# A change to a kernel

A Trainium2 kernel in Tile. Each change is traced through the code before it is run; then its result is given, and at the end why.

## The inputs

From the reference program:

~~~python
D_MODEL = 2048
BATCH = 1
SEQ = 256
DEPTH = 1
HEAD_DIM = D_MODEL // 16
FOX_HEADS = 6
SWA_HEADS = 6
SWA_KV_HEADS = 2
MEM_HEADS = 4
MEM_LEN = 256
WINDOW = 128
Q_BLOCK = 128
D_FF = 5632
EPS = 1e-6
NEG_INF = -1e30
FOX_W = FOX_HEADS * HEAD_DIM
SWA_Q_W = SWA_HEADS * HEAD_DIM
SWA_KV_W = SWA_KV_HEADS * HEAD_DIM
MEM_W = MEM_HEADS * HEAD_DIM
MIX_WIDTH = FOX_W + SWA_Q_W + MEM_W
IN_SPLITS = [FOX_W, FOX_W, FOX_W, FOX_HEADS, SWA_Q_W, SWA_KV_W, SWA_KV_W, MEM_W]
IN_WIDTH = int(sum(IN_SPLITS))
IN_CUTS = [int(c) for c in np.cumsum(IN_SPLITS)[:-1]]
kernel_name = "hybrid_fox_swa_memory_macaron"
_drawn_inputs = setup_inputs
def setup_inputs(seed: int = 0) -> dict:
    key = jax.random.key(seed)
    ks = jax.random.split(key, 32)
    f32 = jnp.float32
    def w(k, shape, fan_in):
        return jax.random.normal(k, shape, f32) * (fan_in ** -0.5)
    def gain(k, shape):
        return 1.0 + 0.02 * jax.random.normal(k, shape, f32)
    L = DEPTH
    return {
        "x": jax.random.normal(ks[0], (BATCH, SEQ, D_MODEL), f32),
        "mem": jax.random.normal(ks[1], (BATCH, MEM_LEN, D_MODEL), f32),
        "ffn1_norm": gain(ks[2], (L, D_MODEL)),
        "ffn1_gate": w(ks[3], (L, D_MODEL, D_FF), D_MODEL),
        "ffn1_up": w(ks[4], (L, D_MODEL, D_FF), D_MODEL),
        "ffn1_down": w(ks[5], (L, D_FF, D_MODEL), D_FF),
        "mix_norm": gain(ks[6], (L, D_MODEL)),
        "mem_norm": gain(ks[7], (L, D_MODEL)),
        "w_in": w(ks[8], (L, D_MODEL, IN_WIDTH), D_MODEL),
        "forget_bias": jax.random.uniform(ks[9], (L, FOX_HEADS), f32, 1.0, 4.0),
        "w_mem_k": w(ks[10], (L, D_MODEL, MEM_W), D_MODEL),
        "w_mem_v": w(ks[11], (L, D_MODEL, MEM_W), D_MODEL),
        "fox_q_gain": gain(ks[12], (L, HEAD_DIM)),
        "fox_k_gain": gain(ks[13], (L, HEAD_DIM)),
        "swa_q_gain": gain(ks[14], (L, HEAD_DIM)),
        "swa_k_gain": gain(ks[15], (L, HEAD_DIM)),
        "swa_sinks": jax.random.normal(ks[16], (L, SWA_HEADS), f32),
        "mem_q_gain": gain(ks[17], (L, HEAD_DIM)),
        "mem_k_gain": gain(ks[18], (L, HEAD_DIM)),
        "w_out": w(ks[19], (L, MIX_WIDTH, D_MODEL), MIX_WIDTH),
        "ffn2_norm": gain(ks[20], (L, D_MODEL)),
        "ffn2_gate": w(ks[21], (L, D_MODEL, D_FF), D_MODEL),
        "ffn2_up": w(ks[22], (L, D_MODEL, D_FF), D_MODEL),
        "ffn2_down": w(ks[23], (L, D_FF, D_MODEL), D_FF),
    }
def setup_inputs(seed=0):
    import zlib
    import numpy as np
    out = dict(_drawn_inputs(seed))
    spreads = {}
    factors = {'ffn1_norm': 6.214,
     'mix_norm': 6.513,
     'mem_norm': 8.0,
     'fox_q_gain': 8.0,
     'fox_k_gain': 8.0,
     'swa_q_gain': 8.0,
     'swa_k_gain': 8.0,
     'swa_sinks': 103.597,
     'mem_q_gain': 8.0,
     'mem_k_gain': 8.0,
     'ffn2_norm': 7.552}
    for name, (base, spread) in spreads.items():
        noise = np.random.default_rng([zlib.crc32(name.encode()), seed]).standard_normal(out[name].shape)
        drawn = base * np.exp(spread * noise) if base else spread * noise
        out[name] = __import__('jax').numpy.asarray(drawn.astype(out[name].dtype))
    for name, factor in factors.items():
        out[name] = (out[name] * factor).astype(out[name].dtype)
    return out
~~~

## The kernel

This version passes the check below.

~~~python
from contextlib import ExitStack
import concourse.bass as bass
import concourse.tile as tile
from concourse import mybir
from concourse.masks import make_identity
from concourse._compat import with_exitstack
F32 = mybir.dt.float32
F32R = mybir.dt.float32r
I32 = mybir.dt.int32
AF = mybir.ActivationFunctionType
ALU = mybir.AluOpType
AX = mybir.AxisListType
PSUM = bass.MemoryType.PSUM
P = 128
D = 2048
NK = D // P
SEQ = 256
NT = SEQ // P
DFF = 5632
NF = DFF // P
HD = 128
NEG = -1e30
EPS = 1e-6
KB = 2
RSQRT_SEED = float(0x5F3759DF)
FOX_Q, FOX_K, FOX_V, FOX_F = 0, 768, 1536, 2304
SWA_Q, SWA_K, SWA_V, MEM_Q = 2310, 3078, 3334, 3590
class Lanes:
    def __init__(self):
        self.queue, self.free, self.lane, self.done = [], [], [None, None], set()
    def put(self, name, make, needs=()):
        self.queue.append((name, make, needs))
    def run(self, name, gen):
        self.free.append([name, gen, 0])
    def _step(self, item):
        item[2] -= 1
        if item[2] > 0:
            return True
        try:
            item[2] = next(item[1])
            return True
        except StopIteration:
            self.done.add(item[0])
            return False
    def tick(self):
        self.free = [i for i in self.free if self._step(i)]
        started = False
        for n in range(2):
            if self.lane[n] is None and not started:
                for q in self.queue:
                    if all(d in self.done for d in q[2]):
                        self.queue.remove(q)
                        self.lane[n] = [q[0], q[1](f"l{n}"), 0]
                        started = True
                        break
            if self.lane[n] is not None and not self._step(self.lane[n]):
                self.lane[n] = None
    def finish(self, *names):
        while not all(n in self.done for n in names):
            self.tick()
@with_exitstack
def hybrid_layer(ctx, tc, x, mem, ffn1_norm, ffn1_gate, ffn1_up, ffn1_down, mix_norm, mem_norm,
                 w_in, forget_bias, w_mem_k, w_mem_v, fox_q_gain, fox_k_gain, swa_q_gain,
                 swa_k_gain, swa_sinks, mem_q_gain, mem_k_gain, w_out, ffn2_norm, ffn2_gate,
                 ffn2_up, ffn2_down, out):
    nc = tc.nc
    x, mem, out = x[0], mem[0], out[0]
    gate1, up1, down1 = ffn1_gate[0], ffn1_up[0], ffn1_down[0]
    gate2, up2, down2 = ffn2_gate[0], ffn2_up[0], ffn2_down[0]
    w_in, w_mem_k, w_mem_v, w_out = w_in[0], w_mem_k[0], w_mem_v[0], w_out[0]
    cpool = ctx.enter_context(tc.tile_pool(name="const", bufs=1))
    r1 = ctx.enter_context(tc.tile_pool(name="r1", bufs=1))
    wpool = ctx.enter_context(tc.tile_pool(name="w", bufs=2))
    small = ctx.enter_context(tc.tile_pool(name="small", bufs=3))
    shift = ctx.enter_context(tc.tile_pool(name="shift", bufs=1))
    shift.tile([P, 8], F32, name="shift")
    ps = ctx.enter_context(tc.tile_pool(name="ps", bufs=1, space=PSUM))
    dpool = ctx.enter_context(tc.tile_pool(name="scratch", bufs=1, space=bass.MemoryType.DRAM))
    def psum(tag, name):
        return ps.tile([P, 2, 512], F32, tag=tag, bufs=2 if tag == "acc" else 1, name=name)
    lanes = Lanes()
    XLOAD = {}
    opening = ExitStack()
    opening.enter_context(tc.manual_schedule())
    x_sb = cpool.tile([P, NT, D], F32, name="x_sb")
    xv = x.rearrange("(t p) d -> p t d", p=P)
    graw1 = cpool.tile([NK, P], F32, name="graw1")
    def load_x(queue, k0, nk):
        cols = slice(k0 * P, (k0 + nk) * P)
        queue.dma_start(x_sb[:, :, cols], xv[:, :, cols])
    load_x(nc.sync, 0, 2)
    nc.scalar.dma_start(graw1, ffn1_norm[0].rearrange("(k p) -> k p", p=P))
    load_x(nc.scalar, 2, 2)
    first_w = [wpool.tile([P, KB, 512], F32, tag="raw", bufs=4, name=f"first_w{i}") for i in range(2)]
    for k in range(2 * KB):
        nc.sync.dma_start(first_w[k // KB][:, k % KB, :], gate1[k * P:(k + 1) * P, 0:512])
    load_x(nc.sync, 4, 2)
    ident = cpool.tile([P, P], F32, name="ident")
    make_identity(nc, ident)
    ones = cpool.tile([P, P], F32, name="ones")
    nc.gpsimd.memset(ones, 1.0)
    warm = cpool.tile([P, 1], F32, name="warm")
    nc.scalar.activation(warm, ones[:, 0:1], AF.Silu)
    gT = cpool.tile([P, 4 * NK + 6], F32, name="gT")
    idle = psum("l1", "idle")
    for _ in range(10):
        nc.tensor.transpose(idle[:, 0, 0:P], ident, ident)
    gps = psum("l1", "gps1")
    nc.tensor.transpose(gps[:, 0, 0:NK], graw1, ident[0:NK, 0:NK])
    nc.vector.tensor_copy(gT[:, 0:NK], gps[:, 0, 0:NK])
    G_FFN1, G_MIX, G_MEM, G_FFN2, G_HEAD = 0, 16, 32, 48, 64
    NG = 3 * NK + 6
    graw = cpool.tile([NG, P], F32, name="graw")
    bias6 = cpool.tile([P, 6], F32, name="bias6")
    sink6 = cpool.tile([P, 6], F32, name="sink6")
    nsink6 = cpool.tile([P, 6], F32, name="nsink6")
    tri3 = cpool.tile([P, 3 * P], F32, name="tri3")
    tri = tri3[:, 0:P]
    cmask = cpool.tile([P, 3 * P], F32, name="cmask")
    dist = cpool.tile([P, 3 * P], F32, name="dist")
    def constants(tag):
        for i, g in enumerate((mix_norm, mem_norm, ffn2_norm)):
            nc.gpsimd.dma_start(graw[i * NK:(i + 1) * NK, :], g[0].rearrange("(k p) -> k p", p=P))
        for i, g in enumerate((fox_q_gain, fox_k_gain, swa_q_gain, swa_k_gain, mem_q_gain, mem_k_gain)):
            nc.gpsimd.dma_start(graw[3 * NK + i:3 * NK + i + 1, :], g)
        nc.gpsimd.dma_start(bias6, forget_bias.to_broadcast([P, 6]))
        nc.gpsimd.dma_start(sink6, swa_sinks.to_broadcast([P, 6]))
        nc.gpsimd.memset(tri3, 1.0)
        for i in range(2):
            nc.gpsimd.affine_select(out=tri3[:, i * P:(i + 1) * P], in_=tri3[:, i * P:(i + 1) * P],
                                    compare_op=ALU.is_ge, fill=0.0, base=0, pattern=[[1, P]],
                                    channel_multiplier=-1)
        nc.gpsimd.memset(cmask, 0.0)
        for i in (0, 2):
            nc.gpsimd.affine_select(out=cmask[:, i * P:(i + 1) * P], in_=cmask[:, i * P:(i + 1) * P],
                                    compare_op=ALU.is_ge, fill=NEG, base=0, pattern=[[-1, P]],
                                    channel_multiplier=1)
        nc.gpsimd.iota(dist[:, 0:P], pattern=[[-1, P]], base=0, channel_multiplier=1,
                       allow_small_or_imprecise_dtypes=True)
        nc.gpsimd.iota(dist[:, P:3 * P], pattern=[[-1, 2 * P]], base=P, channel_multiplier=1,
                       allow_small_or_imprecise_dtypes=True)
        for i, (base, mult, step) in enumerate(((0, 1, -1), (-1, -1, 1), (0, 1, -1))):
            nc.gpsimd.affine_select(out=dist[:, i * P:(i + 1) * P], in_=dist[:, i * P:(i + 1) * P],
                                    compare_op=ALU.is_ge, fill=1e33, base=base, pattern=[[step, P]],
                                    channel_multiplier=mult)
        yield 4
        gp = psum(tag, "gps")
        nc.tensor.transpose(gp[:, 0, 0:NG], graw, ident[0:NG, 0:NG])
        yield 1
        nc.vector.tensor_copy(gT[:, NK:NK + NG], gp[:, 0, 0:NG])
        for i in (0, 2, 4):
            nc.vector.tensor_scalar(out=gT[:, 64 + i:65 + i], in0=gT[:, 64 + i:65 + i],
                                    scalar1=float(HD) ** -0.5, scalar2=None, op0=ALU.mult)
        tc.keep_in_program_order(
            nc.vector.tensor_scalar(out=nsink6, in0=sink6, scalar1=-1.0, scalar2=None, op0=ALU.mult))
    def rsqrt(ss, n, inv, name):
        v = small.tile([P, 16], F32, tag="rs_v", name=f"v_{name}")[:, :n]
        t = small.tile([P, 16], I32, tag="rs_t", name=f"t_{name}")[:, :n]
        y = small.tile([P, 16], I32, tag="rs_y", name=f"y_{name}")[:, :n]
        nc.vector.tensor_scalar(out=v, in0=ss, scalar1=inv, scalar2=EPS, op0=ALU.mult, op1=ALU.add)
        nc.vector.tensor_scalar(out=t, in0=v.bitcast(I32), scalar1=1, scalar2=None,
                                op0=ALU.logical_shift_right)
        nc.vector.tensor_scalar(out=y, in0=t, scalar1=-1.0, scalar2=RSQRT_SEED, op0=ALU.mult, op1=ALU.add)
        nc.vector.tensor_scalar(out=v, in0=v, scalar1=-0.5, scalar2=None, op0=ALU.mult)
        yf, tf = y.bitcast(F32), t.bitcast(F32)
        for _ in range(3):
            nc.vector.tensor_tensor(out=tf, in0=yf, in1=yf, op=ALU.mult)
            nc.vector.tensor_tensor(out=tf, in0=tf, in1=v, op=ALU.mult)
            nc.vector.scalar_tensor_tensor(out=yf, in0=tf, scalar=1.5, in1=yf, op0=ALU.add, op1=ALU.mult)
        return yf
    def load_w(w, k0, nk, c0, width, name):
        raw = wpool.tile([P, KB, 512], F32, tag="raw", bufs=4, name=f"raw_{name}")
        hi = wpool.tile([P, KB, 512], F32R, tag="hi", bufs=3, name=f"hi_{name}")
        lo = wpool.tile([P, KB, 512], F32R, tag="lo", bufs=3, name=f"lo_{name}")
        r, h, l = (t[:, :nk, :width] for t in (raw, hi, lo))
        nc.sync.dma_start(
            r, w[k0 * P:(k0 + nk) * P, c0:c0 + width].rearrange("(k p) c -> p k c", p=P))
        nc.scalar.copy(h, r)
        nc.vector.tensor_tensor(out=l, in0=r, in1=h.bitcast(F32), op=ALU.subtract)
        return h, l
    def split(dst_hi, dst_lo, src):
        nc.scalar.copy(dst_hi, src)
        nc.vector.tensor_tensor(out=dst_lo, in0=src, in1=dst_hi.bitcast(F32), op=ALU.subtract)
    def transpose_chunk(xT, src, k0, nk, g0, name, pause=1, hi_dve=False, tag2=None):
        def stages(tag):
            sv, dst = src(), xT()
            tp = psum(tag, f"tp_{name}").rearrange("p a b -> p (a b)").rearrange("p (k s) -> p k s", k=4)
            tv = [tp[:, k, :] for k in range(4)]
            if tag2 and nk > 1:
                tp2 = psum(tag2, f"tq_{name}")
                tp2 = tp2.rearrange("p a b -> p (a b)").rearrange("p (k s) -> p k s", k=4)
                tv = [(tp2 if k % 2 else tp)[:, k // 2, :] for k in range(4)]
            for k in range(nk):
                for t in range(NT):
                    nc.tensor.transpose(tv[k][:, t * P:(t + 1) * P], sv[:, t, k * P:(k + 1) * P], ident)
            if pause:
                yield pause
            for k in range(nk):
                g = gT[:, g0 + k0 + k:g0 + k0 + k + 1]
                if hi_dve:
                    nc.vector.tensor_scalar(out=dst[:, k0 + k, 0, :], in0=tv[k], scalar1=g, scalar2=None,
                                            op0=ALU.mult)
                else:
                    nc.scalar.activation(dst[:, k0 + k, 0, :], tv[k], AF.Copy, scale=g)
                nc.vector.scalar_tensor_tensor(out=dst[:, k0 + k, 1, :], in0=tv[k], scalar=g,
                                               in1=dst[:, k0 + k, 0, :].bitcast(F32), op0=ALU.mult,
                                               op1=ALU.subtract)
            yield 1
        return stages
    def quad_transposes(dst, src):
        sv = src.rearrange("p t (k b s) -> p b t k s", b=4, s=32)
        dv = dst.rearrange("p k (t a s) -> p a t k s", t=NT, s=32)
        for a in range(4):
            for b in range(4):
                tc.keep_in_program_order(
                    nc.vector.transpose(out=dv[32 * b:32 * b + 32, a], in_=sv[32 * a:32 * a + 32, b]))
                if b % 2:
                    yield 1
    def square_sums(ss, src, c):
        for t in range(NT):
            junk = small.tile([P, 512], F32, tag="junk", bufs=2, name="junk")
            tc.keep_in_program_order(
                nc.scalar.activation(junk, src[:, t, :], AF.Square, accum_out=ss[:, t, c:c + 1]))
    def row_rstd(ss, name):
        tot = small.tile([P, NT], F32, tag="rowtot", name=f"tot_{name}")
        nc.vector.tensor_reduce(out=tot, in_=ss, axis=AX.X, op=ALU.add)
        return rsqrt(tot, NT, 1.0 / D, name)
    def mm_rows(acc, aT, kt, wh, wl, first, last):
        w = wh.shape[-1]
        for t in range(NT):
            hi, lo = aT[:, kt, 0, t * P:(t + 1) * P], aT[:, kt, 1, t * P:(t + 1) * P]
            nc.tensor.matmul(acc[:, t, :w], hi, wh, start=first, stop=False)
            nc.tensor.matmul(acc[:, t, :w], hi, wl, start=False, stop=False)
            nc.tensor.matmul(acc[:, t, :w], lo, wh, start=False, stop=last)
    def project(acc, aT, w, c0, width, kts, nk_all, done, name, before=None):
        for k0, n in kts:
            k = k0
            while k < k0 + n:
                b = min(KB, k0 + n - k)
                if before:
                    before(k)
                wh, wl = load_w(w, k, b, c0, width, f"{name}_{k}")
                for j in range(b):
                    mm_rows(acc, aT, k + j, wh[:, j, :], wl[:, j, :], done == 0, done == nk_all - 1)
                    done += 1
                k += b
                lanes.tick()
        return done
    def project_end(acc, aT, w, c0, k0, n, name, landed):
        tiles = []
        for k in range(k0, k0 + n, KB):
            wh, wl = load_w(w, k, KB, c0, 512, f"{name}_{k}")
            tiles += [(wh[:, j, :], wl[:, j, :]) for j in range(KB)]
        for t in range(NT):
            for j, (wh, wl) in enumerate(tiles):
                hi, lo = (aT[:, k0 + j, i, t * P:(t + 1) * P] for i in range(2))
                nc.tensor.matmul(acc[:, t, :], hi, wh, start=False, stop=False)
                nc.tensor.matmul(acc[:, t, :], hi, wl, start=False, stop=False)
                nc.tensor.matmul(acc[:, t, :], lo, wh, start=False, stop=j == n - 1)
            for c, width in ((0, 256), (256, 256)) if t else ((0, 512),):
                landed(t, c, width)
        lanes.tick()
    def project_first(acc, aT, w, x_tiles, ordered, name):
        pairs = [[wpool.tile([P, KB, 512], F32R, tag=tag, bufs=3, name=f"{tag}_{name}_{2 * i}")
                  for tag in ("hi", "lo")] for i in range(2)]
        def split_one(k):
            h, l = (t[:, k % KB, :] for t in pairs[k // KB])
            split(h, l, first_w[k // KB][:, k % KB, :])
            return h, l
        def batch(k):
            if k in XLOAD:
                load_x(nc.sync, *XLOAD[k])
            return load_w(w, k, KB, 0, 512, f"{name}_{k}")
        x_tiles(0)
        wh, wl = split_one(0)
        x_tiles(1)
        for a, v in ((0, wh), (1, wh), (0, wl)):
            for t in range(NT):
                nc.tensor.matmul(acc[:, t, :], aT[:, 0, a, t * P:(t + 1) * P], v, start=a == 0 and v is wh,
                                 stop=False)
        one = split_one(1)
        x_tiles(2)
        mm_rows(acc, aT, 1, *one, False, False)
        lanes.tick()
        two, three = split_one(2), split_one(3)
        mm_rows(acc, aT, 2, *two, False, False)
        nxt = batch(4)
        x_tiles(4)
        mm_rows(acc, aT, 3, *three, False, False)
        lanes.tick()
        for k in range(4, NK, KB):
            (wh, wl), nxt = nxt, batch(k + KB) if k + KB < NK else None
            if k == 6:
                ordered()
            x_tiles(k + KB)
            for j in range(KB):
                mm_rows(acc, aT, k + j, wh[:, j, :], wl[:, j, :], False, k + j == NK - 1)
            lanes.tick()
    def ffn(xT, before, first, stats, wg, wu, wd, after, last, name):
        with tc.tile_pool(name=f"h_{name}", bufs=1, reuse_waits="tile") as hpool, \
                tc.tile_pool(name=f"ht_{name}", bufs=2, reuse_waits="tile") as htmp:
            hT = hpool.tile([P, NF, 2, SEQ], F32R, name=f"hT_{name}")
            def transpose_h(j, h):
                raw = htmp.tile([P, 4, SEQ], F32, tag="raw", bufs=1, name=f"hr_{name}{j}")
                yield from quad_transposes(raw, h)
                for b in range(2):
                    f = slice(4 * j + 2 * b, 4 * j + 2 * b + 2)
                    split(hT[:, f, 0, :], hT[:, f, 1, :], raw[:, 2 * b:2 * b + 2, :])
                    yield 1
            rstd = None
            for j in range(DFF // 512):
                acc = psum("acc", f"g{name}{j}")
                if j == 0 and first:
                    project_first(acc, xT, wg, *first, f"{name}g{j}")
                else:
                    project(acc, xT, wg, j * 512, 512, [(0, NK)], NK, 0, f"{name}g{j}",
                            None if j else before)
                if j == 0:
                    rstd = stats()
                g = htmp.tile([P, NT, 512], F32, tag="g", bufs=2, name=f"gs{name}{j}")
                for t in range(NT):
                    nc.scalar.activation(g[:, t, :], acc[:, t, :], AF.Silu, scale=rstd[:, t:t + 1])
                acc = psum("acc", f"u{name}{j}")
                project(acc, xT, wu, j * 512, 512, [(0, NK)], NK, 0, f"{name}u{j}")
                for t in range(NT):
                    nc.vector.scalar_tensor_tensor(out=g[:, t, :], in0=acc[:, t, :],
                                                   scalar=rstd[:, t:t + 1], in1=g[:, t, :],
                                                   op0=ALU.mult, op1=ALU.mult)
                lanes.run(f"hT{name}{j}", transpose_h(j, g))
            def before_d(k):
                if k >= NF - 4:
                    lanes.finish(f"hT{name}{DFF // 512 - 1}")
            for c in range(4):
                acc = psum("acc", f"d{name}{c}")
                def landed(t, c0, width):
                    xc = x_sb[:, t, c * 512 + c0:c * 512 + c0 + width]
                    nc.vector.scalar_tensor_tensor(out=xc, in0=acc[:, t, c0:c0 + width], scalar=0.5, in1=xc,
                                                   op0=ALU.mult, op1=ALU.add)
                    after(c, t, c0, width)
                ending = 2 if last and c == 3 else 0
                project(acc, hT, wd, c * 512, 512, [(0, NF - ending)], NF, 0, f"{name}d{c}",
                        None if c else before_d)
                if ending:
                    project_end(acc, hT, wd, c * 512, NF - ending, ending, f"{name}d{c}", landed)
                else:
                    for t in range(NT):
                        landed(t, 0, 512)
    def xchunk(c):
        return x_sb[:, :, c * 512:(c + 1) * 512]
    ss0 = cpool.tile([P, NT, 4], F32, name="ss0")
    ss1 = cpool.tile([P, NT, 4], F32, name="ss1")
    ssm = cpool.tile([P, NT, 4], F32, name="ssm")
    ss2 = cpool.tile([P, NT, 4], F32, name="ss2")
    x0T = r1.tile([P, NK, 2, SEQ], F32R, tag="r1", name="x0T")
    XLOAD.update({6: (6, 2), 8: (8, 4), 10: (12, 4)})
    XTRANS = {0: (0, 1), 1: (1, 1), 2: (2, 2), 4: (4, 2), 6: (6, 2), 8: (8, 4), 12: (12, 4)}
    def x_tiles(k):
        if k in XTRANS:
            k0, nk = XTRANS[k]
            cut = x_sb[:, :, k0 * P:(k0 + nk) * P]
            tags = ("l1", "l0") if k0 == 1 else ("l0", "l1")
            for _ in transpose_chunk(lambda: x0T, lambda: cut, k0, nk, G_FFN1, f"x0_{k0}", 0, k0 == 0,
                                     tags[1])(tags[0]):
                pass
    def sum_stages(ss, src, c, wait=None):
        yield 2 + c if wait is None else wait
        square_sums(ss, src(c), c)
    def after_x0T():
        yield 7
    for c in range(4):
        lanes.run(f"ss0_{c}", sum_stages(ss0, xchunk, c, 4 + c))
    lanes.run("x0T", after_x0T())
    lanes.put("consts", constants, ("x0T",))
    memv = mem.rearrange("(t p) d -> p t d", p=P)
    memTs = []
    def mem_raw(c):
        raw = wpool.tile([P, NT, 512], F32, tag="raw", bufs=4, name=f"mraw{c}")
        nc.sync.dma_start(raw, memv[:, :, c * 512:(c + 1) * 512])
        return raw
    def mem_stages_T(c):
        def stages(tag):
            raw = mem_raw(c)
            yield 3
            yield from transpose_chunk(lambda: memTs[0], lambda: raw, 4 * c, 4, G_MEM, f"mem{c}")(tag)
            square_sums(ssm, raw, c)
        return stages
    def after1(c, t, c0, width):
        if t == 0:
            return
        if c == 0:
            memTs.append(r1.tile([P, NK, 2, SEQ], F32R, tag="r1", name="memT"))
        if c < 2:
            for i in (2 * c, 2 * c + 1):
                lanes.put(f"memT{i}", mem_stages_T(i), ("consts",))
        square_sums(ss1, xchunk(c), c)
    def stats0():
        lanes.finish(*(f"ss0_{c}" for c in range(4)))
        return row_rstd(ss0, "x0")
    ffn(x0T, None, (x_tiles, opening.close), stats0, gate1, up1, down1, after1, False, "a")
    memT = memTs[0]
    lanes.finish("memT3")
    with tc.tile_pool(name="mix", bufs=1, reuse_waits="tile") as mx, \
            tc.tile_pool(name="mixt", bufs=2, reuse_waits="tile") as mt:
        rm = row_rstd(ssm, "mem")
        def heads_T(acc, nh, r, gi, dst, name, off=0):
            q = mt.tile([P, NT, 512], F32, tag="q", name=f"q_{name}")
            s = small.tile([P, NT, 4], F32, tag="hs", name=f"hs_{name}")
            cols = lambda h: slice(off + h * HD, off + (h + 1) * HD)
            nc.vector.memset(s, 1.0)
            for t in range(NT):
                for h in range(nh):
                    junk = small.tile([P, HD], F32, tag="junkh", bufs=2, name="junkh")
                    nc.scalar.activation(junk, acc[:, t, cols(h)], AF.Square, scale=r[:, t:t + 1],
                                         accum_out=s[:, t, h:h + 1])
                yield 1
            rq = rsqrt(s.rearrange("p t h -> p (t h)"), NT * 4, 1.0 / HD, name)
            rq = rq.rearrange("p (t h) -> p t h", t=NT)
            nc.vector.tensor_tensor(out=rq, in0=rq, in1=r[:, :, None].to_broadcast([P, NT, 4]),
                                    op=ALU.mult)
            yield 2
            for t in range(NT):
                for h in range(nh):
                    nc.scalar.activation(q[:, t, h * HD:(h + 1) * HD], acc[:, t, cols(h)], AF.Copy,
                                         scale=rq[:, t, h:h + 1])
            yield 2
            tv = acc.rearrange("p a b -> p (a b)")[:, :nh * SEQ].rearrange("p (h s) -> p h s", h=nh)
            for h in range(nh):
                for t in range(NT):
                    nc.tensor.transpose(tv[:, h, t * P:(t + 1) * P], q[:, t, h * HD:(h + 1) * HD], ident)
            yield 1
            nc.scalar.activation(dst, tv, AF.Copy, scale=gT[:, G_HEAD + gi:G_HEAD + gi + 1])
        mkT = mx.tile([P, 4, SEQ], F32, name="mkT")
        mv = mx.tile([P, NT, 512], F32, name="mv")
        x1T = mx.tile([P, NK, 2, SEQ], F32R, name="x1T")
        for c in range(4):
            lanes.put(f"x1T{c}", transpose_chunk(lambda: x1T, lambda c=c: xchunk(c), 4 * c, 4, G_MIX,
                                                 f"x1_{c}"))
        r1s = row_rstd(ss1, "x1")
        acc = psum("acc", "mk")
        project(acc, memT, w_mem_k, 0, 512, [(0, NK)], NK, 0, "mk")
        lanes.run("mk", heads_T(acc, 4, rm, 5, mkT, "mk"))
        acc = psum("acc", "mv")
        project(acc, memT, w_mem_v, 0, 512, [(0, NK)], NK, 0, "mv")
        lanes.finish("x1T3", "mk")
        qkv = r1.tile([P, 32 * SEQ], F32, tag="r1", name="qkv")
        slots = qkv.rearrange("p (n s) -> p n s", s=SEQ)
        mqT, fqT, fkT = slots[:, 0:4, :], slots[:, 4:10, :], slots[:, 10:16, :]
        sqT, skT = slots[:, 16:22, :], slots[:, 22:24, :]
        fv = slots[:, 24:30, :].rearrange("p n s -> p (n s)").rearrange("p (t w) -> p t w", t=NT)
        sv = slots[:, 30:32, :]
        mixT = mx.tile([P, 16, 2, SEQ], F32R, name="mixT")
        z = mx.tile([P, NT, 6], F32, name="z")
        lf = mx.tile([P, NT, 6], F32, name="lf")
        cq = mx.tile([P, NT, 6], F32, name="cq")
        nck_all = mx.tile([P, 6, 3 * P], F32, name="nck_all")
        nck = nck_all[0:6, 0, :]
        nck_dram = dpool.tile([6, 3 * P], F32, name="nck_dram")
        def rows(acc, r, dst, c0=0):
            for t in range(NT):
                w = dst.shape[-1]
                nc.scalar.activation(dst[:, t, :], acc[:, t, c0:c0 + w], AF.Copy, scale=r[:, t:t + 1])
            yield 1
        def chunk(c0, width, name):
            acc = psum("acc", name)
            project(acc, x1T, w_in, c0, width, [(0, NK)], NK, 0, name)
            return acc
        def put_heads(h0, po):
            split(mixT[:, h0:h0 + 2, 0, :], mixT[:, h0:h0 + 2, 1, :], po[:, :, 0:SEQ])
        def normalise(p, sm, segs, name):
            ri = small.tile([P, NT, 2], F32, tag="ri", name=f"ri_{name}")
            nc.vector.reciprocal(out=ri, in_=sm)
            for i in range(2):
                for t in range(NT):
                    nc.vector.tensor_scalar(out=p[:, i, segs[t]], in0=p[:, i, segs[t]],
                                            scalar1=ri[:, t, i:i + 1], scalar2=None, op0=ALU.mult)
        def add_mask():
            yield 6
            for h in range(6):
                nc.vector.tensor_tensor(out=nck_all[:, h, :], in0=nck_all[:, h, :], in1=cmask, op=ALU.add)
                yield 1
        def forget(tag):
            nc.vector.scalar_tensor_tensor(out=lf, in0=z, scalar=-1.0, in1=z, op0=ALU.mult, op1=ALU.min)
            nc.scalar.activation(lf, lf, AF.Exp)
            nc.scalar.activation(lf, lf, AF.Ln, bias=1.0)
            nc.vector.scalar_tensor_tensor(out=lf, in0=z, scalar=0.0, in1=lf, op0=ALU.min, op1=ALU.subtract)
            yield 3
            cp = psum(tag, "cps")
            nc.tensor.matmul(cp[:, 0, 0:6], tri, lf[:, 0, :], start=True, stop=True)
            nc.tensor.matmul(cp[:, 0, 8:14], ones, lf[:, 0, :], start=True, stop=False)
            nc.tensor.matmul(cp[:, 0, 8:14], tri, lf[:, 1, :], start=False, stop=True)
            nc.tensor.matmul(cp[0:6, 1, 0:3 * P], lf[:, 0, :], tri3, start=True, stop=False)
            nc.tensor.matmul(cp[0:6, 1, 2 * P:3 * P], lf[:, 1, :], tri, start=False, stop=True)
            yield 1
            for t in range(NT):
                nc.vector.tensor_copy(cq[:, t, :], cp[:, 0, 8 * t:8 * t + 6])
            nc.vector.tensor_scalar(out=nck, in0=cp[0:6, 1, 0:3 * P], scalar1=-1.0, scalar2=None,
                                    op0=ALU.mult)
            nc.gpsimd.dma_start(nck_dram, nck)
            nc.gpsimd.dma_start(nck_all.rearrange("p h s -> p (h s)"),
                              nck_dram.rearrange("h s -> (h s)")[None, :].to_broadcast([P, 6 * 3 * P]))
            lanes.run("mask", add_mask())
        SEG = (slice(0, P), slice(P, 3 * P))
        def logits(tag, h0, qT, kT, fox, name):
            sp = psum(tag, f"s_{name}")
            for i in range(2):
                q, k = qT(h0 + i), kT(h0 + i)
                for t, keys in enumerate((k[:, 0:P], k)):
                    nc.tensor.matmul(sp[:, i, SEG[t]], q[:, t * P:(t + 1) * P], keys, start=True, stop=True)
            if fox:
                s = mx.tile([P, 2, 3 * P], F32, name=f"ss_{name}")
            else:
                s = mt.tile([P, 2, 512], F32, tag="s", name=f"ss_{name}")[:, :, 0:3 * P]
            nm = small.tile([P, NT, 2], F32, tag="nm", name=f"nm_{name}")
            sm = small.tile([P, NT, 2], F32, tag="sm", name=f"sm_{name}")
            yield 3
            for i in range(2):
                if fox:
                    for t in range(NT):
                        nc.vector.scalar_tensor_tensor(
                            out=s[:, i, SEG[t]], in0=sp[:, i, SEG[t]], scalar=cq[:, t, h0 + i:h0 + i + 1],
                            in1=nck_all[:, h0 + i, SEG[t]], op0=ALU.add, op1=ALU.add)
                else:
                    slope = 2.0 ** (-8.0 * (h0 + i + 1) / 6)
                    nc.vector.scalar_tensor_tensor(out=s[:, i, :], in0=dist, scalar=-slope,
                                                   in1=sp[:, i, 0:3 * P], op0=ALU.mult, op1=ALU.add)
            for t in range(NT):
                nc.vector.tensor_reduce(out=nm[:, t, :], in_=s[:, :, SEG[t]], axis=AX.X, op=ALU.max,
                                        negate=True)
            if not fox:
                nc.vector.tensor_tensor(out=nm, in0=nm,
                                        in1=nsink6[:, None, h0:h0 + 2].to_broadcast([P, NT, 2]),
                                        op=ALU.min)
            yield 3
            if not fox:
                es = small.tile([P, NT, 2], F32, tag="es", name=f"es_{name}")
                nc.vector.tensor_tensor(out=es, in0=nm,
                                        in1=sink6[:, None, h0:h0 + 2].to_broadcast([P, NT, 2]),
                                        op=ALU.add)
                nc.scalar.activation(es, es, AF.Exp)
            for i in range(2):
                for t in range(NT):
                    nc.scalar.activation(s[:, i, SEG[t]], s[:, i, SEG[t]], AF.Exp,
                                         bias=nm[:, t, i:i + 1], accum_out=sm[:, t, i:i + 1])
            yield 3
            if not fox:
                nc.vector.tensor_tensor(out=sm, in0=sm, in1=es, op=ALU.add)
            normalise(s, sm, SEG, name)
            yield 1
            pp = psum(tag, f"pt_{name}")
            for i in range(2):
                for j in range(3):
                    nc.tensor.transpose(pp[:, i, j * P:(j + 1) * P], s[:, i, j * P:(j + 1) * P], ident)
            yield 1
            pTs[name] = s
            nc.scalar.copy(s, pp[:, :, 0:3 * P])
            yield 1
        pTs = {}
        def values(tag, h0, v, mix0, name):
            po = psum(tag, f"o_{name}")
            pT = pTs[name]
            for i in range(2):
                v0, v1 = v(h0 + i)
                nc.tensor.matmul(po[:, i, 0:SEQ], v0, pT[:, i, 0:SEQ], start=True, stop=False)
                nc.tensor.matmul(po[:, i, P:SEQ], v1, pT[:, i, SEQ:3 * P], start=False, stop=True)
            yield 2
            put_heads(mix0 + h0, po)
        def fox_logits(h0):
            return lambda tag: logits(tag, h0, lambda h: fqT[:, h, :], lambda h: fkT[:, h, :], True,
                                      f"f{h0}")
        def fox_values(h0):
            return lambda tag: values(tag, h0, lambda h: (fv[:, 0, h * HD:(h + 1) * HD],
                                                          fv[:, 1, h * HD:(h + 1) * HD]), 0, f"f{h0}")
        def swa_pair(h0):
            def v(h):
                g = h // 3
                return sv[:, 0, g * HD:(g + 1) * HD], sv[:, 1, g * HD:(g + 1) * HD]
            def stages(tag):
                yield from logits(tag, h0, lambda h: sqT[:, h, :], lambda h: skT[:, h // 3, :], False,
                                  f"w{h0}")
                yield from values(tag, h0, v, 6, f"w{h0}")
            return stages
        def mem_pair(h0):
            return lambda tag: mem_stages(tag, h0)
        def mem_stages(tag, h0):
            name = f"m{h0}"
            sp = psum(tag, f"s_{name}")
            for i in range(2):
                for t in range(NT):
                    nc.tensor.matmul(sp[:, i, t * SEQ:(t + 1) * SEQ], mqT[:, h0 + i, t * P:(t + 1) * P],
                                     mkT[:, h0 + i, :], start=True, stop=True)
            nm = small.tile([P, 2, NT], F32, tag="nmm", name=f"nm_{name}")
            yield 2
            nc.vector.tensor_reduce(out=nm, in_=sp.rearrange("p i (t s) -> p i t s", t=NT), axis=AX.X,
                                    op=ALU.max, negate=True)
            s = mt.tile([P, 2, 512], F32, tag="s", name=f"ss_{name}")
            sm = small.tile([P, NT, 2], F32, tag="sm", name=f"sm_{name}")
            segs = [slice(t * SEQ, (t + 1) * SEQ) for t in range(NT)]
            yield 1
            for i in range(2):
                for t in range(NT):
                    nc.scalar.activation(s[:, i, segs[t]], sp[:, i, segs[t]], AF.Exp,
                                         bias=nm[:, i, t:t + 1], accum_out=sm[:, t, i:i + 1])
            yield 1
            normalise(s, sm, segs, name)
            yield 3
            pp = psum(tag, f"pt_{name}")
            for i in range(2):
                for t in range(NT):
                    for k in range(2):
                        nc.tensor.transpose(pp[:, i, k * SEQ + t * P:k * SEQ + (t + 1) * P],
                                            s[:, i, t * SEQ + k * P:t * SEQ + (k + 1) * P], ident)
            yield 2
            pT = s
            nc.scalar.copy(pT, pp)
            yield 1
            po = psum(tag, f"o_{name}")
            for i in range(2):
                for k in range(2):
                    nc.tensor.matmul(po[:, i, 0:SEQ], mv[:, k, (h0 + i) * HD:(h0 + i + 1) * HD],
                                     pT[:, i, k * SEQ:(k + 1) * SEQ], start=k == 0, stop=k == 1)
            yield 1
            put_heads(12 + h0, po)
        lanes.run("mv", rows(acc, rm, mv))
        acc = chunk(MEM_Q, 512, "mq")
        lanes.run("mq", heads_T(acc, 4, r1s, 4, mqT, "mq"))
        for h in (0, 2):
            lanes.put(f"m{h}", mem_pair(h), ("mk", "mv", "mq"))
        acc = chunk(FOX_F, 390, "sqa")
        for t in range(NT):
            nc.vector.scalar_tensor_tensor(out=z[:, t, :], in0=acc[:, t, 0:6], scalar=r1s[:, t:t + 1],
                                           in1=bias6, op0=ALU.mult, op1=ALU.add)
        lanes.run("sqa", heads_T(acc, 3, r1s, 2, sqT[:, 0:3, :], "sqa", 6))
        lanes.put("forget", forget)
        acc = chunk(SWA_K, 512, "skv")
        lanes.run("sv", rows(acc, r1s, sv, 256))
        lanes.run("sk", heads_T(acc, 2, r1s, 3, skT, "sk"))
        lanes.put("w0", swa_pair(0), ("sqa", "sk", "sv"))
        acc = chunk(SWA_Q + 384, 384, "sqb")
        lanes.run("sqb", heads_T(acc, 3, r1s, 2, sqT[:, 3:6, :], "sqb"))
        for h in (2, 4):
            lanes.put(f"w{h}", swa_pair(h), ("sqa", "sqb", "sk", "sv"))
        for half, (a, b) in (("a", (0, 3)), ("b", (3, 6))):
            for g, (c0, dst) in enumerate(((FOX_Q, fqT), (FOX_K, fkT))):
                name = f"f{'qk'[g]}{half}"
                acc = chunk(c0 + a * HD, 384, name)
                lanes.run(name, heads_T(acc, 3, r1s, g, dst[:, a:b, :], name))
            if half == "a":
                lanes.put("f0", fox_logits(0), ("mask", "fqa", "fka"))
            else:
                for h in (2, 4):
                    lanes.put(f"f{h}", fox_logits(h), ("mask", "fqa", "fka", "fqb", "fkb"))
        for half, a in (("a", 0), ("b", 384)):
            acc = chunk(FOX_V + a, 384, f"fv{half}")
            lanes.run(f"fv{half}", rows(acc, r1s, fv[:, :, a:a + 384]))
            if half == "a":
                lanes.put("v0", fox_values(0), ("f0", "fva"))
            else:
                for h in (2, 4):
                    lanes.put(f"v{h}", fox_values(h), (f"f{h}", "fva", "fvb"))
        lanes.finish("w0", "w2", "w4", "m0", "m2")
        early, late = [(6, 10)], [(0, 6)]
        accs, done = [], []
        for c in range(2):
            accs.append(psum("acc", f"wo{c}"))
            done.append(project(accs[c], mixT, w_out, c * 512, 512, early, 16, 0, f"wo{c}e"))
        lanes.finish("v0", "v2", "v4")
        x2T = r1.tile([P, NK, 2, SEQ], F32R, tag="r1", name="x2T")
        for c in range(4):
            if c < 2:
                acc = accs[c]
                project(acc, mixT, w_out, c * 512, 512, late, 16, done[c], f"wo{c}l")
            else:
                acc = psum("acc", f"wo{c}")
                project(acc, mixT, w_out, c * 512, 512, [(0, 16)], 16, 0, f"wo{c}")
            xc = xchunk(c)
            nc.vector.tensor_tensor(out=xc, in0=acc, in1=xc, op=ALU.add)
            lanes.put(f"bT{c}", transpose_chunk(lambda: x2T, lambda c=c: xchunk(c), 4 * c, 4, G_FFN2,
                                                f"x2_{c}"))
            lanes.run(f"ss2_{c}", sum_stages(ss2, xchunk, c, 3))
        lanes.finish("bT2")
    ov = out.rearrange("(t p) d -> p t d", p=P)
    def store(c, t, c0, width):
        cols = slice(c * 512 + c0, c * 512 + c0 + width)
        (nc.sync, nc.scalar)[t ^ (c0 > 0)].dma_start(ov[:, t, cols], x_sb[:, t, cols])
    def stats2():
        lanes.finish("ss2_3")
        return row_rstd(ss2, "x2")
    ffn(x2T, lambda k: lanes.finish("bT3") if k == 12 else None, None, stats2, gate2, up2, down2, store, True, "b")
_INS = ["x", "mem", "ffn1_norm", "ffn1_gate", "ffn1_up", "ffn1_down", "mix_norm", "mem_norm", "w_in",
        "forget_bias", "w_mem_k", "w_mem_v", "fox_q_gain", "fox_k_gain", "swa_q_gain", "swa_k_gain",
        "swa_sinks", "mem_q_gain", "mem_k_gain", "w_out", "ffn2_norm", "ffn2_gate", "ffn2_up",
        "ffn2_down"]
_OUTS = [((1, 256, 2048), "float32")]
def kernel(**inputs):
    import numpy as _np
    import concourse.bacc as _bacc
    import concourse.tile as _tile
    from concourse import mybir as _mybir
    from concourse.bass_utils import run_bass_kernel_spmd as _run
    nc = _bacc.Bacc("TRN2", target_bir_lowering=False, num_devices=1)
    arrays, args = {}, []
    for name in _INS:
        a = _np.ascontiguousarray(inputs[name])
        arrays[f"in_{name}_dram"] = a
        args.append(nc.dram_tensor(f"in_{name}_dram", a.shape, _mybir.dt.from_np(a.dtype), kind="ExternalInput").ap())
    for i, (shape, dtype) in enumerate(_OUTS):
        dt = _mybir.dt.from_np(_np.dtype(dtype))
        args.append(nc.dram_tensor(f"out_{i}_dram", shape, dt, kind="ExternalOutput").ap())
    with _tile.TileContext(nc) as tc:
        hybrid_layer(tc, *args)
    r = _run(nc, [arrays], core_ids=[0])
    got = tuple(r.results[0][f"out_{i}_dram"] for i in range(len(_OUTS)))
    return got[0]
~~~

## The check

Each version is built for the chip and then run in the instruction-level simulator with its race detector on. The run must end, and the outputs must be finite and agree with the reference within bounds. A version can fail by a data race, a semaphore race, a deadlock, NaN or inf, wrong values, a read of memory that it has not written, or a refusal by the build. The simulator fills memory that was never written with NaN and refuses most reads of bytes that still belong to an earlier tile. Tile gives a tile its slot at its first write; tiles of one tag take their slots in the order in which the code first writes them, while other ready work may be reordered; a deadlock over slots is found when the kernel is built.

## Change 1, to the kernel above

~~~diff
--- before.py
+++ after.py
@@ -207,15 +207,39 @@
                                                op1=ALU.subtract)
             yield 1
         return stages
-    def quad_transposes(dst, src):
-        sv = src.rearrange("p t (k b s) -> p b t k s", b=4, s=32)
-        dv = dst.rearrange("p k (t a s) -> p a t k s", t=NT, s=32)
+    def turn_out(tmp, src, name):
+        for t in range(NT):
+            tc.keep_in_program_order(
+                nc.vector.transpose(
+                    out=tmp.rearrange("p (t b k s) -> p t k b s", b=4, t=NT, s=32)[:, t],
+                    in_=src[:, t, :].rearrange("p (k b f) -> p k b f", b=4, f=32)))
+        yield 2
+        far = dpool.tile([NT, 4, 32, 4, P], F32, name=f"far_{name}")
         for a in range(4):
-            for b in range(4):
-                tc.keep_in_program_order(
-                    nc.vector.transpose(out=dv[32 * b:32 * b + 32, a], in_=sv[32 * a:32 * a + 32, b]))
-                if b % 2:
-                    yield 1
+            nc.sync.dma_start(far[:, :, :, a, :].rearrange("t b f n -> f (t b) n"),
+                              tmp[32 * a:32 * a + 32, :].rearrange("f (c n) -> f c n", n=P))
+        yield 2
+        return far
+    def turn_in(dst, far):
+        nc.sync.dma_start(dst.rearrange("p (t n) -> p t n", t=NT), far.rearrange("t b f a n -> (b f) t (a n)"))
+        yield 3
+    def turned(dst):
+        return dst.rearrange("p (c k s) -> p k c s", c=4 * NT, s=32)
+    def scaled(xT, raw, k0, g0):
+        rv = turned(raw)
+        for k in range(4):
+            g = gT[:, g0 + k0 + k:g0 + k0 + k + 1]
+            hi, lo = (xT[:, k0 + k, i, :].rearrange("p (c s) -> p c s", s=32) for i in range(2))
+            nc.scalar.activation(hi, rv[:, k], AF.Copy, scale=g)
+            nc.vector.scalar_tensor_tensor(out=lo, in0=rv[:, k], scalar=g, in1=hi.bitcast(F32), op0=ALU.mult,
+                                           op1=ALU.subtract)
+            if k % 2:
+                yield 1
+    def turn_chunk(xT, src, tile, k0, g0, name):
+        far = yield from turn_out(tile(f"out_{name}"), src, name)
+        raw = tile(f"in_{name}")
+        yield from turn_in(raw, far)
+        yield from scaled(xT, raw, k0, g0)
     def square_sums(ss, src, c):
         for t in range(NT):
             junk = small.tile([P, 512], F32, tag="junk", bufs=2, name="junk")
@@ -296,16 +320,20 @@
             for j in range(KB):
                 mm_rows(acc, aT, k + j, wh[:, j, :], wl[:, j, :], False, k + j == NK - 1)
             lanes.tick()
-    def ffn(xT, before, first, stats, wg, wu, wd, after, last, name):
+    def ffn(xT, before, first, stats, wg, wu, wd, after, beside, last, name):
         with tc.tile_pool(name=f"h_{name}", bufs=1, reuse_waits="tile") as hpool, \
                 tc.tile_pool(name=f"ht_{name}", bufs=2, reuse_waits="tile") as htmp:
             hT = hpool.tile([P, NF, 2, SEQ], F32R, name=f"hT_{name}")
+            def turn_tile(n):
+                return htmp.tile([P, 4 * SEQ], F32, tag="turn", bufs=2, name=f"turn_{n}")
             def transpose_h(j, h):
-                raw = htmp.tile([P, 4, SEQ], F32, tag="raw", bufs=1, name=f"hr_{name}{j}")
-                yield from quad_transposes(raw, h)
-                for b in range(2):
-                    f = slice(4 * j + 2 * b, 4 * j + 2 * b + 2)
-                    split(hT[:, f, 0, :], hT[:, f, 1, :], raw[:, 2 * b:2 * b + 2, :])
+                far = yield from turn_out(turn_tile(f"out_{name}{j}"), h, f"{name}{j}")
+                raw = turn_tile(f"in_{name}{j}")
+                yield from turn_in(raw, far)
+                for b in (0, 2):
+                    f = slice(4 * j + b, 4 * j + b + 2)
+                    split(*(hT[:, f, i, :].rearrange("p k (c s) -> p k c s", s=32) for i in range(2)),
+                          turned(raw)[:, b:b + 2])
                     yield 1
             rstd = None
             for j in range(DFF // 512):
@@ -330,6 +358,8 @@
             def before_d(k):
                 if k >= NF - 4:
                     lanes.finish(f"hT{name}{DFF // 512 - 1}")
+            if beside:
+                beside(htmp, turn_tile)
             for c in range(4):
                 acc = psum("acc", f"d{name}{c}")
                 def landed(t, c0, width):
@@ -345,6 +375,8 @@
                 else:
                     for t in range(NT):
                         landed(t, 0, 512)
+            if beside:
+                lanes.finish("turns_a")
     def xchunk(c):
         return x_sb[:, :, c * 512:(c + 1) * 512]
     ss0 = cpool.tile([P, NT, 4], F32, name="ss0")
@@ -373,32 +405,32 @@
     lanes.put("consts", constants, ("x0T",))
     memv = mem.rearrange("(t p) d -> p t d", p=P)
     memTs = []
-    def mem_raw(c):
-        raw = wpool.tile([P, NT, 512], F32, tag="raw", bufs=4, name=f"mraw{c}")
-        nc.sync.dma_start(raw, memv[:, :, c * 512:(c + 1) * 512])
-        return raw
-    def mem_stages_T(c):
-        def stages(tag):
-            raw = mem_raw(c)
+    def turns_a(htmp, turn_tile):
+        yield 10
+        lanes.finish("consts")
+        memTs.append(r1.tile([P, NK, 2, SEQ], F32R, tag="r1", name="memT"))
+        for c in range(4):
+            raw = htmp.tile([P, NT, 512], F32, tag="g", bufs=2, name=f"mraw{c}")
+            nc.sync.dma_start(raw, memv[:, :, c * 512:(c + 1) * 512])
             yield 3
-            yield from transpose_chunk(lambda: memTs[0], lambda: raw, 4 * c, 4, G_MEM, f"mem{c}")(tag)
+            yield from turn_chunk(memTs[0], raw, turn_tile, 4 * c, G_MEM, f"m{c}")
             square_sums(ssm, raw, c)
-        return stages
+        for c in range(3):
+            while c not in x1_there:
+                yield 1
+            fars.append((yield from turn_out(turn_tile(f"out_x1{c}"), xchunk(c), f"x1{c}")))
+    fars, x1_there = [], set()
+    def beside_a(htmp, turn_tile):
+        lanes.run("turns_a", turns_a(htmp, turn_tile))
     def after1(c, t, c0, width):
-        if t == 0:
-            return
-        if c == 0:
-            memTs.append(r1.tile([P, NK, 2, SEQ], F32R, tag="r1", name="memT"))
-        if c < 2:
-            for i in (2 * c, 2 * c + 1):
-                lanes.put(f"memT{i}", mem_stages_T(i), ("consts",))
-        square_sums(ss1, xchunk(c), c)
+        if t == NT - 1:
+            x1_there.add(c)
+            square_sums(ss1, xchunk(c), c)
     def stats0():
         lanes.finish(*(f"ss0_{c}" for c in range(4)))
         return row_rstd(ss0, "x0")
-    ffn(x0T, None, (x_tiles, opening.close), stats0, gate1, up1, down1, after1, False, "a")
+    ffn(x0T, None, (x_tiles, opening.close), stats0, gate1, up1, down1, after1, beside_a, False, "a")
     memT = memTs[0]
-    lanes.finish("memT3")
     with tc.tile_pool(name="mix", bufs=1, reuse_waits="tile") as mx, \
             tc.tile_pool(name="mixt", bufs=2, reuse_waits="tile") as mt:
         rm = row_rstd(ssm, "mem")
@@ -432,16 +464,29 @@
         mkT = mx.tile([P, 4, SEQ], F32, name="mkT")
         mv = mx.tile([P, NT, 512], F32, name="mv")
         x1T = mx.tile([P, NK, 2, SEQ], F32R, name="x1T")
-        for c in range(4):
-            lanes.put(f"x1T{c}", transpose_chunk(lambda: x1T, lambda c=c: xchunk(c), 4 * c, 4, G_MIX,
-                                                 f"x1_{c}"))
+        def turn_tile(n):
+            return mt.tile([P, 4 * SEQ], F32, tag="s", name=f"turn_{n}")
+        def turns_x1():
+            raws = []
+            for c in range(2):
+                raws.append(turn_tile(f"in_x1{c}"))
+                yield from turn_in(raws[c], fars[c])
+            for c in range(2):
+                yield from scaled(x1T, raws[c], 4 * c, G_MIX)
+            out = turn_tile("out_x13")
+            fars.append((yield from turn_out(out, xchunk(3), "x13")))
+            for c in (2, 3):
+                raws.append(turn_tile(f"in_x1{c}"))
+                yield from turn_in(raws[c], fars[c])
+                yield from scaled(x1T, raws[c], 4 * c, G_MIX)
+        lanes.run("x1T", turns_x1())
         r1s = row_rstd(ss1, "x1")
         acc = psum("acc", "mk")
         project(acc, memT, w_mem_k, 0, 512, [(0, NK)], NK, 0, "mk")
         lanes.run("mk", heads_T(acc, 4, rm, 5, mkT, "mk"))
         acc = psum("acc", "mv")
         project(acc, memT, w_mem_v, 0, 512, [(0, NK)], NK, 0, "mv")
-        lanes.finish("x1T3", "mk")
+        lanes.finish("mk")
         qkv = r1.tile([P, 32 * SEQ], F32, tag="r1", name="qkv")
         slots = qkv.rearrange("p (n s) -> p n s", s=SEQ)
         mqT, fqT, fkT = slots[:, 0:4, :], slots[:, 4:10, :], slots[:, 10:16, :]
@@ -462,7 +507,8 @@
             yield 1
         def chunk(c0, width, name):
             acc = psum("acc", name)
-            project(acc, x1T, w_in, c0, width, [(0, NK)], NK, 0, name)
+            project(acc, x1T, w_in, c0, width, [(0, NK)], NK, 0, name,
+                    lambda k: k == 12 and lanes.finish("x1T"))
             return acc
         def put_heads(h0, po):
             split(mixT[:, h0:h0 + 2, 0, :], mixT[:, h0:h0 + 2, 1, :], po[:, :, 0:SEQ])
@@ -509,7 +555,8 @@
             if fox:
                 s = mx.tile([P, 2, 3 * P], F32, name=f"ss_{name}")
             else:
-                s = mt.tile([P, 2, 512], F32, tag="s", name=f"ss_{name}")[:, :, 0:3 * P]
+                s = mt.tile([P, 4 * SEQ], F32, tag="s", name=f"ss_{name}")
+                s = s.rearrange("p (i s) -> p i s", i=2)[:, :, 0:3 * P]
             nm = small.tile([P, NT, 2], F32, tag="nm", name=f"nm_{name}")
             sm = small.tile([P, NT, 2], F32, tag="sm", name=f"sm_{name}")
             yield 3
@@ -592,7 +639,7 @@
             yield 2
             nc.vector.tensor_reduce(out=nm, in_=sp.rearrange("p i (t s) -> p i t s", t=NT), axis=AX.X,
                                     op=ALU.max, negate=True)
-            s = mt.tile([P, 2, 512], F32, tag="s", name=f"ss_{name}")
+            s = mt.tile([P, 4 * SEQ], F32, tag="s", name=f"ss_{name}").rearrange("p (i s) -> p i s", i=2)
             sm = small.tile([P, NT, 2], F32, tag="sm", name=f"sm_{name}")
             segs = [slice(t * SEQ, (t + 1) * SEQ) for t in range(NT)]
             yield 1
@@ -674,10 +721,12 @@
                 project(acc, mixT, w_out, c * 512, 512, [(0, 16)], 16, 0, f"wo{c}")
             xc = xchunk(c)
             nc.vector.tensor_tensor(out=xc, in0=acc, in1=xc, op=ALU.add)
-            lanes.put(f"bT{c}", transpose_chunk(lambda: x2T, lambda c=c: xchunk(c), 4 * c, 4, G_FFN2,
-                                                f"x2_{c}"))
+            if c < 3:
+                lanes.run(f"bT{c}", turn_chunk(x2T, xchunk(c), turn_tile, 4 * c, G_FFN2, f"x2{c}"))
+            else:
+                lanes.put(f"bT{c}", transpose_chunk(lambda: x2T, lambda: xchunk(3), 12, 4, G_FFN2, "x2_3"))
             lanes.run(f"ss2_{c}", sum_stages(ss2, xchunk, c, 3))
-        lanes.finish("bT2")
+        lanes.finish("bT0", "bT1", "bT2")
     ov = out.rearrange("(t p) d -> p t d", p=P)
     def store(c, t, c0, width):
         cols = slice(c * 512 + c0, c * 512 + c0 + width)
@@ -685,7 +734,7 @@
     def stats2():
         lanes.finish("ss2_3")
         return row_rstd(ss2, "x2")
-    ffn(x2T, lambda k: lanes.finish("bT3") if k == 12 else None, None, stats2, gate2, up2, down2, store, True, "b")
+    ffn(x2T, lambda k: lanes.finish("bT3") if k == 12 else None, None, stats2, gate2, up2, down2, store, None, True, "b")
 _INS = ["x", "mem", "ffn1_norm", "ffn1_gate", "ffn1_up", "ffn1_down", "mix_norm", "mem_norm", "w_in",
         "forget_bias", "w_mem_k", "w_mem_v", "fox_q_gain", "fox_k_gain", "swa_q_gain", "swa_k_gain",
         "swa_sinks", "mem_q_gain", "mem_k_gain", "w_out", "ffn2_norm", "ffn2_gate", "ffn2_up",
~~~

### Trace

1. Hunks in order.
   - `quad_transposes` is replaced by `turn_out` (two whole-width DVE transposes, four DMAs to a DRAM tile `far`), `turn_in` (one DMA back), `turned`, `scaled` and `turn_chunk`.
   - `ffn` gains `beside`. In `htmp`, tag "raw" bufs=1 becomes "turn" bufs=2, and `transpose_h` uses it. `lanes.finish("turns_a")` comes before the pools close.
   - The mem path leaves PSUM lanes and the `wpool` tag "raw". `turns_a` runs beside the down projection, with mem loads in tag "g", and also sends x1 chunks 0 to 2 to DRAM.
   - In mix, `turns_x1` uses `mt` tag "s". `finish("x1T3")` goes, and `chunk` finishes "x1T" at k == 12.
   - `logits` and `mem_stages` declare "s" flat. bT0 to bT2 become `turn_chunk`; bT3 stays on PE.

2. Are the values placed right? The DVE transpose works on independent 32×32 blocks, as the Trainium skill's VectorE page says. With `in_` as `p k b f` and `out` as `p k b s` over a `(t b k s)` layout, tmp[32a+f, t, b, k, s] = src[32a+s, t, 128k+32b+f]. Both operands are [128,4,4,32], SBUF fp32, three free dims. The block spans exactly the innermost 32, so the walk by blocks agrees on both sides.

3. The DMA out: `far[:, :, :, a, :]` has strides t 65536, b 16384, f 512, n 1. `(t b)` merges since 4·16384 = 65536. The source is [32, 8, 128] from partition 32a. So far[t,b,f,a,(k s)] holds tmp[32a+f, t, b, k, s]. The four values of a fill every element.

4. The DMA in: `"t b f a n -> (b f) t (a n)"` merges b and f since 32·512 = 16384, giving [128, 2, 512], equal to `dst`. dst[32b+f, (t a), k, s] = src[32a+s, t, 128k+32b+f]. `turned` with c = 8 gives column 32c+s = 128t+32a+s at partition 32b+f. That is the transpose. Partitions come from dim 0 on both SBUF sides.

5. Shapes in `scaled`: `rv[:, k]` is [128,8,32] and so are `hi` and `lo`. In `transpose_h`, `split` gets [128,2,8,32] on each operand. The operands are SBUF on ACT and DVE, with F32R outputs as before. The scale columns are `g0 + k0 + k`, the ones `transpose_chunk` used.

6. Does the read of `far` overtake its writes? The Trainium skill's DMA page says same-queue DMAs are not ordered, so a completion wait is needed. `far` is a `dpool` tile and both accesses name it, so Tile records the RAW and emits the wait. Names are distinct (`far_a0`, `far_m0`, `far_x10`, `far_x20`, ...), and `far` carries no tag. Explicitly named bufs=1 tiles in `const` (`bias6`, `sink6`, `tri3`) and the fox `ss_` tiles live side by side, so a name serves as the tag.

7. Space in ffn, in bytes per partition rounded to 32. const: x_sb 16384, graw1, ident, ones and graw 2048, tri3, cmask and dist 4608, warm 32, gT 288, the three six-column tiles 96, four ss 128: 23584. r1: 32768. w: 16384+12288+12288 = 40960. small: 576 + junk 4096 + junkh 1024 + seven tiny tags 672 = 6368. shift: 32. That is 103712. hT is 44·2·256·4 = 90112, and ht is 8192+8192 = 16384. The sum is 210208 against about 212,800 (about 208 KiB), leaving about 2,600. It fits, though narrowly. Mix does not grow: the flat "s" is the same 4096 bytes.

8. Ticks of `transpose_h`: transposes at 1, DMAs at 3, in at 5, splits at 8 and 9, done at 10. Each j is followed by 16 ticks, so hT 0 to 39 are written before d0. For j=10, `before_d` finishes it at k=40, before rows 40 to 43 are read.

9. `turns_a`: first step at tick 1, next at 11, when hTa10 is done. `lanes.finish("consts")` runs inside a tick; were consts pending, it would re-enter a running generator. consts needs x0T (about 8 ticks) and finishes in a few more, against 176 ticks before the down phase. The while loop does not spin.

10. Mem chunks start at ticks 11, 23, 35, 47 and end at 59. x1 chunk 0 landed after tick 22, chunk 1 after 44, chunk 2 after 66. `turn_out` begins at 59, 63, 67 and ends at 71, under the 88 ticks available. `x1_there.add(c)` comes after both `landed` writes, so the read of `x_sb` follows them in program order. All ssm columns are written. memT's first write in the r1 slot comes after every x0T read has been traced.

11. Slots in ffn a: "turn" goes out, in, out, in. Each "out" has its last reader (the four DMAs) traced before "in" is written, and each "in" is read before the next "out". "g": mraw0 takes the slot of a g whose turn is traced. No release depends on a later-coded write of the same tag.

12. The removed `finish("x1T3")` matters: does the first `chunk` read x1T rows already written? turns_x1 ticks: in0 at 1, in1 at 4, scaled c0 at 7 and 8, c1 at 9 and 10, out3 at 11, its DMAs at 13, in2 at 15, scaled c2 at 18 and 19, in3 at 20, scaled c3 at 23 and 24, done at 25.

13. mk supplies ticks 1 to 8, mv 9 to 16. "mk" starts at 9 and steps at 9, 10, 11, 13, 15, 16, so its finish adds none. mq: k=0 is traced before tick 17, k=8 after tick 20, k=10 after 21. Rows 8 and 9 were written at 18, rows 10 and 11 at 19. At k=12 the finish runs to 25, so rows 12 to 15 are written before their load and matmuls. `before` is called ahead of `mm_rows`, and k takes exactly the value 12. Margin: three ticks at k=8.

14. "s" slots there: raws0, raws1, out_x13 (after raws0's reads), in_x12 (after raws1's), in_x13 (after out_x13's DMAs). m0 and m2 are put only after mq. No cycle.

15. x2: bT0 writes out at 1 and in at 5; bT1, started after three ticks, writes out at 4 and in at 8. Order A, B, A, B: bT0's out is last read at 3, bT1's at 6. bT2 starts after 11, when bT0 is done; bT1's last scaled is at 12, and bT2's out at 12 takes the slot bT0's in left. Its in at 16 finds one free too. All three are finished before `mt` closes. bT3 is in PSUM lanes and is finished by k=12 of the first gate projection. x2T's first write follows the finish of v0, v2, v4, the last qkv readers.

16. Weighing: no fault found. The riskiest access is the read of x1T rows 8 to 15 in the mq chunk. It is closed by the tick count for rows 8 to 11 and by `lambda k: k == 12 and lanes.finish("x1T")` for the rest. What remains uncertain is the narrow SBUF total and builder checks on the wide transpose. The forecast is that the version passes.

Verdict before the run: it passes the check (chance of passing: 84 in 100).

### Result

The version passed the check.

## Why change 1 passed

A near version read memory that it had not written, or went out of bounds:

~~~text
RuntimeError: Attempt to read data for sbuf tensor x1T_5422 (id: 897) accessed memory that's potentially conflicting with
  - hT_a_132 (line 321, id: 26)
~~~

From that version to this one (the hunks that bear on the fault; 6 others are left out):

~~~diff
--- before.py
+++ after.py
@@ -215,20 +215,20 @@
                     in_=src[:, t, :].rearrange("p (k b f) -> p k b f", b=4, f=32)))
         yield 2
-        far = dpool.tile([NT, 4, 32, 4, P], F32, tag="far", bufs=2, name=f"far_{name}")
+        far = dpool.tile([NT, 4, 32, 4, P], F32, name=f"far_{name}")
         for a in range(4):
             nc.sync.dma_start(far[:, :, :, a, :].rearrange("t b f n -> f (t b) n"),
                               tmp[32 * a:32 * a + 32, :].rearrange("f (c n) -> f c n", n=P))
         yield 2
+        return far
+    def turn_in(dst, far):
         nc.sync.dma_start(dst.rearrange("p (t n) -> p t n", t=NT), far.rearrange("t b f a n -> (b f) t (a n)"))
         yield 3
     def turned(dst):
         return dst.rearrange("p (c k s) -> p k c s", c=4 * NT, s=32)
-    def turn_chunk(xT, src, tiles, k0, g0, name):
-        sv, dst, (tmp, raw) = src(), xT(), tiles()
-        yield from turn(raw, tmp, sv, name)
+    def scaled(xT, raw, k0, g0):
         rv = turned(raw)
         for k in range(4):
             g = gT[:, g0 + k0 + k:g0 + k0 + k + 1]
-            hi, lo = (dst[:, k0 + k, i, :].rearrange("p (c s) -> p c s", s=32) for i in range(2))
+            hi, lo = (xT[:, k0 + k, i, :].rearrange("p (c s) -> p c s", s=32) for i in range(2))
             nc.scalar.activation(hi, rv[:, k], AF.Copy, scale=g)
             nc.vector.scalar_tensor_tensor(out=lo, in0=rv[:, k], scalar=g, in1=hi.bitcast(F32), op0=ALU.mult,
@@ -401,23 +406,29 @@
     memv = mem.rearrange("(t p) d -> p t d", p=P)
     memTs = []
-    def mem_stages_T(htmp, turn_tiles):
+    def turns_a(htmp, turn_tile):
+        yield 10
+        lanes.finish("consts")
+        memTs.append(r1.tile([P, NK, 2, SEQ], F32R, tag="r1", name="memT"))
         for c in range(4):
             raw = htmp.tile([P, NT, 512], F32, tag="g", bufs=2, name=f"mraw{c}")
             nc.sync.dma_start(raw, memv[:, :, c * 512:(c + 1) * 512])
-            yield 4
-            yield from turn_chunk(lambda: memTs[0], lambda: raw, lambda: turn_tiles(f"m{c}"), 4 * c, G_MEM, f"m{c}")
+            yield 3
+            yield from turn_chunk(memTs[0], raw, turn_tile, 4 * c, G_MEM, f"m{c}")
             square_sums(ssm, raw, c)
-            yield 1
-    def mem_turns(htmp, turn_tiles):
-        lanes.finish("consts")
-        memTs.append(r1.tile([P, NK, 2, SEQ], F32R, tag="r1", name="memT"))
-        lanes.run("memT", mem_stages_T(htmp, turn_tiles))
+        for c in range(3):
+            while c not in x1_there:
+                yield 1
+            fars.append((yield from turn_out(turn_tile(f"out_x1{c}"), xchunk(c), f"x1{c}")))
+    fars, x1_there = [], set()
+    def beside_a(htmp, turn_tile):
+        lanes.run("turns_a", turns_a(htmp, turn_tile))
     def after1(c, t, c0, width):
         if t == NT - 1:
+            x1_there.add(c)
             square_sums(ss1, xchunk(c), c)
     def stats0():
         lanes.finish(*(f"ss0_{c}" for c in range(4)))
         return row_rstd(ss0, "x0")
-    ffn(x0T, None, (x_tiles, opening.close), stats0, gate1, up1, down1, after1, mem_turns, False, "a")
+    ffn(x0T, None, (x_tiles, opening.close), stats0, gate1, up1, down1, after1, beside_a, False, "a")
     memT = memTs[0]
     with tc.tile_pool(name="mix", bufs=1, reuse_waits="tile") as mx, \
@@ -454,11 +465,19 @@
         mv = mx.tile([P, NT, 512], F32, name="mv")
         x1T = mx.tile([P, NK, 2, SEQ], F32R, name="x1T")
-        def tiles(n):
-            return [mt.tile([P, 4 * SEQ], F32, tag="s", name=f"turn{i}_{n}") for i in range(2)]
-        def turn_x(xT, name, g0, c):
-            return turn_chunk(lambda: xT, lambda: xchunk(c), lambda: tiles(f"{name}{c}"), 4 * c, g0, f"{name}{c}")
+        def turn_tile(n):
+            return mt.tile([P, 4 * SEQ], F32, tag="s", name=f"turn_{n}")
         def turns_x1():
-            for c in range(4):
-                yield from turn_x(x1T, "x1", G_MIX, c)
+            raws = []
+            for c in range(2):
+                raws.append(turn_tile(f"in_x1{c}"))
+                yield from turn_in(raws[c], fars[c])
+            for c in range(2):
+                yield from scaled(x1T, raws[c], 4 * c, G_MIX)
+            out = turn_tile("out_x13")
+            fars.append((yield from turn_out(out, xchunk(3), "x13")))
+            for c in (2, 3):
+                raws.append(turn_tile(f"in_x1{c}"))
+                yield from turn_in(raws[c], fars[c])
+                yield from scaled(x1T, raws[c], 4 * c, G_MIX)
         lanes.run("x1T", turns_x1())
         r1s = row_rstd(ss1, "x1")
~~~

The weakest place is `chunk(MEM_Q, 512, "mq")`, the first reader of `x1T`. Its only explicit guard is `lambda k: k == 12 and lanes.finish("x1T")`, so rows 0 to 11 depend on lane pacing. Tile orders a read after a write only if the code issues the write first.

Here `turns_a` has already sent x1 chunks 0 to 2 to DRAM, so `turns_x1` starts with `turn_in`. Counted from `lanes.run("x1T", turns_x1())`, `scaled` writes rows 0 to 3 at ticks 7 and 8, rows 4 to 7 at 9 and 10, rows 8 and 9 at 18, and rows 10 and 11 at 19. `mk` and `mv` spend 16 ticks, so `mq` issues its k=8 reads after tick 20 and its k=10 reads after tick 21. The finish at k == 12 runs ticks 23 to 25 and completes rows 12 to 15.

The near version did each chunk's whole round trip in mix: `for c in range(4): yield from turn_x(...)`. Rows 8 and 9 then came at tick 26, after the k=8 reads had been issued. Its message, `x1T_5422` conflicting with `hT_a_132`, fits: the bytes still belonged to `hT`. That row 8 was the one is likely, since the message names no row. The rule comes from the message and the code.

On a chip. No chip run of this version is shown, and a pass in the simulator leaves that open.

The trace in hindsight. The forecast was right. Steps 12 and 13 decided it, with the tick table for `turns_x1` against `mq`. Two statements are false. Step 13, "Margin: three ticks at k=8": rows 8 and 9 are written at tick 18 and read after tick 20, so two ticks are spare. Step 11, ""turn" goes out, in, out, in": `turns_a` ends with three outs in a row, `out_x10`, `out_x11` and `out_x12`. They are still safe, as the DMAs of `out_x10` are issued at tick 61 and `out_x12` is written at 67. Step 6 inferred from other tiles that a name serves as the tag. The pass settles the doubts over the about 2,600 spare bytes and the builder's view of the wide transpose.

To carry over. When a producer becomes a staged generator and its consumer waits for it only at a late k, tabulate the tick of each row's write against the tick before each row's first read, for every row ahead of that wait.
